# A change to a kernel

A Trainium2 kernel in raw Bass for eight cores. Each change is traced through the code before it is run; then its result is given, and at the end why.

## The inputs

From the reference program:

~~~python
D_MODEL = 1024
BATCH = 8
SEQ = 4096
DEPTH = 1
HEAD_DIM = 64
CONV_WIDTH = D_MODEL // 2
CONV_K = 3
LRU_WIDTH = D_MODEL
LRU_HEADS = LRU_WIDTH // HEAD_DIM
LRU_CONV_K = 4
LRU_C = 8.0
MIX_WIDTH = CONV_WIDTH + LRU_WIDTH
IN_COLS = 3 * CONV_WIDTH + 2 * LRU_WIDTH
D_FF = 4 * D_MODEL
EPS = 1e-6
def setup_inputs(seed: int = 0) -> dict:
    key = jax.random.key(seed)
    ks = jax.random.split(key, 20)
    L = DEPTH
    nrm = jax.random.normal
    x = nrm(ks[0], (BATCH, SEQ, D_MODEL), jnp.float32)
    norm_mix_g = 1.0 + 0.02 * nrm(ks[1], (L, D_MODEL), jnp.float32)
    w_in = nrm(ks[2], (L, D_MODEL, IN_COLS), jnp.float32) * D_MODEL ** -0.5
    conv_w = nrm(ks[3], (L, CONV_K, CONV_WIDTH), jnp.float32) * CONV_K ** -0.5
    rnn_conv_w = nrm(ks[4], (L, LRU_CONV_K, LRU_WIDTH), jnp.float32) * LRU_CONV_K ** -0.5
    rnn_conv_b = 0.01 * nrm(ks[5], (L, LRU_WIDTH), jnp.float32)
    w_a = nrm(ks[6], (L, LRU_HEADS, HEAD_DIM, HEAD_DIM), jnp.float32) * HEAD_DIM ** -0.5
    b_a = 0.01 * nrm(ks[7], (L, LRU_WIDTH), jnp.float32)
    w_x = nrm(ks[8], (L, LRU_HEADS, HEAD_DIM, HEAD_DIM), jnp.float32) * HEAD_DIM ** -0.5
    b_x = 0.01 * nrm(ks[9], (L, LRU_WIDTH), jnp.float32)
    a_c = jax.random.uniform(ks[10], (L, LRU_WIDTH), jnp.float32, 0.9, 0.999)
    s = a_c ** (1.0 / LRU_C)
    lru_lambda = jnp.log(s) - jnp.log1p(-s)
    g_norm_conv = 1.0 + 0.02 * nrm(ks[11], (L, CONV_WIDTH), jnp.float32)
    g_norm_rnn = 1.0 + 0.02 * nrm(ks[12], (L, LRU_WIDTH), jnp.float32)
    w_out = nrm(ks[13], (L, MIX_WIDTH, D_MODEL), jnp.float32) * MIX_WIDTH ** -0.5
    norm_mlp_g = 1.0 + 0.02 * nrm(ks[14], (L, D_MODEL), jnp.float32)
    w_mlp_in = nrm(ks[15], (L, D_MODEL, D_FF), jnp.float32) * D_MODEL ** -0.5
    w_mlp_out = nrm(ks[16], (L, D_FF, D_MODEL), jnp.float32) * D_FF ** -0.5
    final_norm_g = 1.0 + 0.02 * nrm(ks[17], (D_MODEL,), jnp.float32)
    return {"x": x, "norm_mix_g": norm_mix_g, "w_in": w_in, "conv_w": conv_w,
            "rnn_conv_w": rnn_conv_w, "rnn_conv_b": rnn_conv_b,
            "w_a": w_a, "b_a": b_a, "w_x": w_x, "b_x": b_x,
            "lru_lambda": lru_lambda, "g_norm_conv": g_norm_conv,
            "g_norm_rnn": g_norm_rnn, "w_out": w_out, "norm_mlp_g": norm_mlp_g,
            "w_mlp_in": w_mlp_in, "w_mlp_out": w_mlp_out,
            "final_norm_g": final_norm_g}
~~~

## The kernel

This version passes the check below. Parts that the changes do not touch are left out, as marked.

~~~python
import contextlib
import numpy as np
import concourse.bass as bass
import concourse.mybir as mybir
from concourse.bass_utils import run_bass_kernel_spmd
F32 = mybir.dt.float32
BF16 = mybir.dt.bfloat16
AF = mybir.ActivationFunctionType
ALU = mybir.AluOpType
AX = mybir.AxisListType
SEQ = 4096
D = 1024
T = 512
NC = SEQ // T
EPS = 1e-6
NMIX = 3
NMLP = 4
NXH, NACC, NTI, NSQ, NRT = 2, 3, 2, 2, 2
CONV12 = [(kind, i) for i in range(3) for kind in ("gc", "v", "gb")]
CONV12[8:] = [("gc", 3), ("gb", 2), ("v", 3), ("gb", 3)]
SEQ20 = [u for t in range(8) for u in (("xr", t), CONV12[t])] + CONV12[8:]
COLUMN = {"xr": 12, "gc": 4, "v": 8, "gb": 0}
ORDER28 = list(range(20, 28)) + [COLUMN[k] + i for k, i in SEQ20]
ORDER = [("gel", j) for j in range(8)] + SEQ20
POS = {u: n for n, u in enumerate(ORDER)}
POS_KINDS = ("gel", "xr", "gc", "v", "gb")
FIRST = [("xr", 0), ("gc", 0), ("xr", 1), ("v", 0)] + ORDER[0:4] + [("xr", 2), ("gb", 0)] + ORDER[4:8]
FIRST += [u for u in SEQ20 if u not in FIRST]
FIRST_CASTS = (2, 0, 3, 1, 4, 5, 6)
NTH = [{u: n for n, u in enumerate(FIRST)}] + [POS] * (NC - 1)
USED = [1 + max(NTH[0][u] for u in ORDER[4 * b:4 * b + 4]) for b in range(7)]
TURN = [(0, 1, 5, 6, 7)] + [(0, 1)] * (NC - 1)
PV_CW = 0
PV_RW = 12
PV_RB = 44
PV_BA = 52
PV_BX = 60
PV_LAM = 68
PV_GC = 76
PV_GR = 80
PV_GMIX = 88
PV_GMLP = 96
PV_GFIN = 104
NPV = 112
NBLK = 26
MLP_NEXT = {3: (4,), 7: (5,), 15: (6, 7)}
MLP_FREE = [16 * (n // 4) + (4, 8, 16, 16)[n % 4] for n in range(16)]
COST = {"W": 1.73, "xr": 1.73, "gc": 1.73, "v": 1.73, "gb": 1.73, "gel": 1.73, "gel0": 1.73, "wo": 2.6}
def pe_units(c):
    W = [("W", 0)]
    out = []
    for t in range(7):
        n = {1: 3, 4: 4}.get(t, 2)
        out += [("xr", t)] + n * W + [CONV12[t]] + (5 - n) * W
    out += [("xr", 7)] + W + [CONV12[7]] + W + [CONV12[8]] + W + CONV12[9:11] + 2 * W + CONV12[11:] + 8 * W
    for j in range(8):
        out += [("wo", j)] + W * (j < 4)
    out += 4 * W
    for j in range(8):
        out += [("gel", j)] + W
    assert out.count(W[0]) == 64
    if c == 0:
        out = [("gel0", i) if kind == "gel" else (kind, i) for kind, i in FIRST] + out[out.index(("wo", 0)):]
    units, n = [], 0
    for u in out:
        if u[0] == "W":
            if c > 0:
                units.append(("W", n))
            n += 1
        elif c < NC and (u[0] != "gel" or c + 1 < NC):
            units.append(u)
    return units
def program_order():
    ev = []
    def put(when, kind, c, i):
        ev.append((when, len(ev), kind, c, i))
    def gelu_unit(end, c, i):
        put(end - COST["gel"], "gel", c, i)
        put(end + 0.2, "gelu", c, i)
        if i % 4 == 3:
            put(end + 0.1, "ldM", c, i // 4)
    for m in range(4):
        put(-1.0, "ldX", 0, m)
    for k in range(8):
        put(0.8 * k, "sqA", 0, k)
        put(0.8 * k + 2.5, "ssA", 0, k)
        put(9.5 + 0.8 * k, "hnA", 0, k)
        put(56.0 + 0.7 * k, "gelu", 0, k)
    put(9.0, "rsA", 0, 0)
    for n in range(7):
        put(22.0 + 6.5 * n, "keepM", 0, FIRST_CASTS[n])
    for k in range(3):
        put(72.0 + 6.5 * k, "keepM", 0, 7 + k)
    base = 18.0
    for c in range(NC + 1):
        s = c - 1
        at = {}
        now = base
        for kind, i in pe_units(c):
            now += COST[kind]
            if c == 0 and kind == "xr" and i >= 3:
                now = max(now, at["xr", i - 1] + 8.0)
            elif c == 0 and kind == "wo" and i == 0:
                now = at["xr", 7] + 30.0
            at[kind, i] = now
        length = now - base
        if c == 0:
            for b in range(7):
                end = max(at["gel0" if kind == "gel" else kind, i] for kind, i in ORDER[4 * b:4 * b + 4])
                put(end + 0.05, "ldM", 0, b)
                if b >= 3:
                    put(end + 14.0, "keepW", 0, b - 3)
        for (kind, i), end in at.items():
            if kind in POS_KINDS and kind != "gel":
                put(end - COST[kind], kind, c, i)
                pos = POS[kind, i]
                if c > 0 and pos % 4 == 3:
                    put(end + 0.05, "ldM", c, pos // 4)
            if kind == "gel0":
                put(end - COST[kind], "gel", 0, i)
                put(end + 0.2, "gcp", 0, i)
            if kind == "W":
                put(end - COST["W"], "W", s, i)
                if i % 16 < 8:
                    put(end + 0.05, "relu", s, i)
                    put(end + 0.05, "z", s, i)
                else:
                    put(end + 0.05, "add", s, i)
                if i >= 56:
                    put(end + 0.05, "sqF", s, i - 56)
                    put(end + 3.6, "ssF", s, i - 56)
                if i % 16 in MLP_NEXT:
                    put(end + 0.1, "ldW", s, i)
                    for k in MLP_NEXT[i % 16]:
                        n = 4 * (i // 16) + k
                        if s == 0 and n < 16:
                            put(end + 9.0, "keepW", 0, n)
            elif kind == "gel":
                gelu_unit(end, c + 1, i)
            elif kind == "xr" and c == 0:
                put(end - 1.0, "pre", c, i)
                put(end + 0.2, "xh", c, i)
                put(end + 1.2, "his", c, i)
                put(end + 1.1, "taps", c, i)
                put(end + 3.6, "xrb", c, i)
                put(end + 5.6, "bd", c, i)
                u = end + 8.1
                if i:
                    u = max(u, u0 + 7.8)
                u0 = u
                put(u + 0.05, "exp1", c, i)
                put(u + 0.05, "ln1", c, i)
                put(u + 1.8, "exp2", c, i)
                put(u + 3.4, "ln2", c, i)
                put(u + 4.1, "st1", c, i)
                put(u + 5.6, "exp3", c, i)
                put(u + 5.4, "st2", c, i)
                put(u + 9.6, "hst", c, i)
                u = max(u, 54.0 + 1.3 * i)
                put(u + 9.7, "y", c, i)
                put(u + 10.3, "sqR", c, i)
                put(u + 12.8, "ssR", c, i)
                if i == 7:
                    put(u + 12.7, "rsR", c, 0)
                    for j in range(8):
                        put(u + 15.1 + 0.8 * j, "ysR", c, j)
                    for k in range(8):
                        put(u + 1.2 + 1.7 * k, "sqA", c + 1, k)
                        put(u + 3.4 + 1.7 * k, "ssA", c + 1, k)
                    put(u + 17.9, "rsA", c + 1, 0)
            elif kind == "xr":
                put(end - 1.0, "pre", c, i)
                put(end + 0.2, "xh", c, i)
                put(end + 1.2, "his", c, i)
                put(end + 1.1, "taps", c, i)
                put(end + 3.6, "xrb", c, i)
                put(end + 5.6, "bd", c, i)
                u = end + 8.1
                put(u + 0.05, "exp1", c, i)
# ... lines 180 to 184 left out
                put(u + 5.4, "st2", c, i)
                put(u + 9.6, "hst", c, i)
                put(u + 8.5, "y", c, i)
                put(u + 10.3, "sqR", c, i)
                put(u + 12.8, "ssR", c, i)
                if i == 7:
                    put(u + 12.7, "rsR", c, 0)
                    for j in range(8):
                        put(u + 15.1 + 0.8 * j, "ysR", c, j)
                    if c + 1 < NC:
                        for k in range(8):
                            put(end + 9.3 + 1.7 * k, "sqA", c + 1, k)
                            put(end + 11.5 + 1.7 * k, "ssA", c + 1, k)
                        put(end + 26.0, "rsA", c + 1, 0)
            elif kind == "gc":
                put(end + 0.5, "gcc", c, i)
            elif kind == "v":
                put(end - 0.05, "prA", c, i)
                put(end + 0.05, "cv", c, i)
                put(end + 1.5, "hsA", c, i)
                put(end + 3.4, "ctap", c, i)
            elif kind == "gb":
                put(end + 2.5, "cy", c, i)
                put(end + 3.4, "csq", c, i)
                if i == 3:
                    put(end + 4.8, "ssC", c, 0)
                    put(end + 5.8, "rsC", c, 0)
                    for j in range(4):
                        put(end + 7.4 + 0.8 * j, "ysC", c, j)
            elif kind == "wo":
                put(end - COST["wo"], "wo", c, i)
                put(end + 0.2, "woe", c, i)
                put(end + 1.1, "sqB", c, i)
                put(end + 2.6, "ssB", c, i)
                if c + 1 < NC:
                    put(end + 0.7, "hnA", c + 1, i)
                if i == 7:
                    put(end + 0.1, "ldO", c, 0)
                    put(end + 4.0, "rsB", c, 0)
                    for k in range(8):
                        put(end + 5.6 + 0.8 * k, "hnB", c, k)
        base += length
        if s >= 0:
            put(base + 4.0, "rsF", s, 0)
            for k in range(8):
                put(base + 5.6 + 0.9 * k, "fin", s, k)
                if k % 2:
                    put(base + 6.6 + 0.9 * k, "store", s, k // 2)
        for m in range(4):
            if c == 0:
                put(45.0 + m, "ldX", 1, m)
                put(base - 24.0 + m, "ldX", 2, m)
            elif c + 2 < NC:
                put(base + 20.0 + m, "ldX", c + 2, m)
    ev.sort()
    return [(kind, c, i) for _, _, kind, c, i in ev]
PLAN = program_order()
SQUARES = {"sqA": "ssA", "sqB": "ssB", "sqF": "ssF", "sqR": "ssR"}
SQ_NO = {(SQUARES[kind], c, i): n for n, (kind, c, i) in enumerate(p for p in PLAN if p[0] in SQUARES)}
assert list(SQ_NO) == [p for p in PLAN if p[0] in SQUARES.values()]
def build():
    nc = bass.Bass("TRN2", target_bir_lowering=False)
    x_d = nc.dram_tensor("x", [NC, 128, 8, T], F32, kind="ExternalInput").ap()
    wf_d = nc.dram_tensor("wf", [NBLK, 128, 4096], F32, kind="ExternalInput").ap()
    bd_d = nc.dram_tensor("bd", [128, 2048], F32, kind="ExternalInput").ap()
    pv_d = nc.dram_tensor("pv", [128, NPV], F32, kind="ExternalInput").ap()
    y_d = nc.dram_tensor("y", [NC, 128, 8, T], F32, kind="ExternalOutput").ap()
    ws_d = nc.dram_tensor("ws", [NBLK, 128, 4096], BF16, kind="Internal").ap()
    with contextlib.ExitStack() as es:
        def sb(name, shape, dt):
            return es.enter_context(nc.sbuf_tensor("s_" + name, shape, dt))
        def sem(name):
            return es.enter_context(nc.semaphore(name))
        mring = [sb(f"mring{i}", [128, 4096], BF16) for i in range(NMIX)]
        fring = [sb(f"fring{i}", [128, 4096], BF16) for i in range(NMLP)]
        X = [sb(f"x{b}", [128, 8, T], F32) for b in range(3)]
        zb = sb("z", [128, 8, T], BF16)
        hTa = sb("hTa", [128, 8, T], BF16)
        hTb = sb("hTb", [128, 8, T], BF16)
# ... lines 264 to 271 left out
        cvh = sb("cvh", [128, 516], F32)
        xrb = [sb(f"xrb{i}", [128, T], BF16) for i in range(2)]
        sq = [sb(f"sq{i}", [128, T], BF16) for i in range(NSQ)]
        rt = [sb(f"rt{i}", [128, T], F32) for i in range(NRT)]
        rsR = sb("rsR", [128, T], F32)
        rsA = rsF = sb("rsAF", [128, T], F32)
        rsB = rsC = sb("rsBC", [128, T], F32)
        bda = sb("bda", [128, 8, 128], BF16)
# ... lines 280 to 290 left out
        banks = [es.enter_context(nc.psum_tensor(f"bank{i}", [128, 512], F32)) for i in range(8)]
        bdst = gl[:, 0:4, :].rearrange("p a (b c) -> p (a b) c", c=128)
        d_pv, d_bd = sem("d_pv"), sem("d_bd")
        d_cast = [sem(f"d_cast{i}") for i in range(NBLK)]
        d_m1 = [sem(f"d_m1{i}") for i in range(10)]
        d_mr = [sem(f"d_mr{i}") for i in range(NMIX)]
        d_f1 = [sem(f"d_f1{i}") for i in range(NMLP)]
        d_fr = [sem(f"d_fr{i}") for i in range(NMLP)]
        d_x = [[sem(f"d_x{b}_{m}") for m in range(4)] for b in range(3)]
        d_y = [[sem(f"d_y{b}_{m}") for m in range(4)] for b in range(3)]
        g_set, v_set, a_set = sem("g_set"), sem("v_set"), sem("a_set")
        p_win, p_bd, p_ss, p_ssC, p_wo, p_W = sem("p_win"), sem("p_bd"), sem("p_ss"), sem("p_ssC"), sem("p_wo"), sem("p_W")
        a_sq, a_csq = sem("a_sq"), sem("a_csq")
        a_rsA, a_rsB, a_rsF, a_rsR, a_rsC = (sem("a_rs" + n) for n in "ABFRC")
        a_gel, a_xh, a_tap, a_xrb, a_lru = sem("a_gel"), sem("a_xh"), sem("a_tap"), sem("a_xrb"), sem("a_lru")
        a_gc, a_rl = sem("a_gc"), sem("a_rl")
        v_hnA, v_hnB, v_tap, v_st = sem("v_hnA"), sem("v_hnB"), sem("v_tap"), sem("v_st")
        v_cv, v_ct, v_cy, v_ysR, v_ysC = sem("v_cv"), sem("v_ct"), sem("v_cy"), sem("v_ysR"), sem("v_ysC")
        v_gcp, v_t0 = sem("v_gcp"), sem("v_t0")
        v_wo, v_add, v_fin = sem("v_wo"), sem("v_add"), sem("v_fin")
        g_pre, g_his, g_hst, g_y = sem("g_pre"), sem("g_his"), sem("g_hst"), sem("g_y")
        g_prA, g_hsA, g_z = sem("g_prA"), sem("g_hsA"), sem("g_z")
        def mix_in(n):
            if n < 3:
                return mring[n], d_m1[n], 16
            if n < 7:
                return fring[n - 3], d_m1[n], 16
            slot = (n - 7) % NMIX
            if n < 10:
                return mring[slot], d_m1[n], 16
            return mring[slot], d_mr[slot], 16 * ((n - 10) // NMIX + 1)
        def mlp_in(n):
            slot = n % NMLP
            if n < 16:
                return slot, d_f1[slot], 16 * (n // NMLP + 1)
            return slot, d_fr[slot], 16 * len(range(16 + (slot - 16) % NMLP, n + 1, NMLP))
        def relu_no(s, i):
            return 32 * s + 8 * (i // 16) + i % 8
        def lru_tiles(c, i):
            if c == 0:
                return X[2][:, i, :], X[2][:, i, :]
            return acc_t[(8 * c + i) % NACC][:], gl[:, i, :]
        def win_bank(c, n):
            return banks[TURN[c][n % len(TURN[c])]]
        with nc.Block() as block:
            @block.sync
            def _(e):
                def load_mix(n):
                    if n < 10 * NC:
                        blk = n % 10
                        e.wait_ge(d_cast[blk], 16)
                        tile, loaded, _ = mix_in(n)
                        e.dma_start(out=tile[:], in_=ws_d[blk]).then_inc(loaded, 16)
                def load_mlp(n):
                    if n < 16 * NC:
                        blk = 10 + n % 16
                        if n < 16 + NMLP:
                            e.wait_ge(d_cast[10 + n - NMLP], 16)
                        e.wait_ge(d_cast[blk], 16)
                        slot = n % NMLP
                        e.dma_start(out=fring[slot][:], in_=ws_d[blk]).then_inc(d_fr[slot], 16)
                def keep_mix(n):
                    tile, loaded, count = mix_in(n)
                    e.wait_ge(loaded, count)
                    e.dma_start(out=ws_d[n], in_=tile[:]).then_inc(d_cast[n], 16)
                def keep_mlp(n):
                    slot, loaded, count = mlp_in(n)
                    e.wait_ge(loaded, count)
                    e.dma_start(out=ws_d[10 + n], in_=fring[slot][:]).then_inc(d_cast[10 + n], 16)
                e.dma_start(out=pv[:], in_=pv_d).then_inc(d_pv, 16)
                for kind, c, i in PLAN:
                    if kind == "ldX":
                        if c >= 3:
                            e.wait_ge(d_y[c % 3][i], 16 * (c // 3))
                        if c == 2:
                            e.wait_ge(v_ysR, 8)
                        e.dma_start(out=X[c % 3][:, 2 * i:2 * i + 2, :], in_=x_d[c][:, 2 * i:2 * i + 2, :]).then_inc(d_x[c % 3][i], 16)
                        if c == 0 and i == 3:
                            e.dma_start(out=bdst, in_=bd_d.rearrange("p (a c) -> p a c", c=128)).then_inc(d_bd, 16)
                    elif kind == "ldM" and c > 0:
                        e.wait_ge(p_win, 28 * c + 4 * i + 4)
                        load_mix(10 * c + i + NMIX)
                    elif kind == "keepM":
                        keep_mix(i)
                    elif kind == "ldO":
                        e.wait_ge(p_wo, 8 * c + 8)
                        for k in range(3):
                            if c == 0:
                                e.wait_ge(d_cast[7 + k], 16)
                            load_mix(10 * c + 7 + k + NMIX)
                    elif kind == "ldW":
                        e.wait_ge(p_W, 64 * c + i + 1)
                        for k in MLP_NEXT[i % 16]:
                            n = 16 * c + 4 * (i // 16) + k
                            if n >= 16:
                                load_mlp(n)
                    elif kind == "keepW":
                        keep_mlp(i)
                    elif kind == "store":
                        e.wait_ge(v_fin, 8 * c + 2 * i + 2)
                        e.dma_start(out=y_d[c][:, 2 * i:2 * i + 2, :], in_=X[c % 3][:, 2 * i:2 * i + 2, :]).then_inc(d_y[c % 3][i], 16)
                for b in range(3):
                    for m in range(4):
                        e.wait_ge(d_y[b][m], 16 * len(range(b, NC, 3)))
            @block.tensor
            def _(e):
# ... lines 397 to 412 left out
                def add_square(bank, kind, c, i):
                    n = SQ_NO[kind, c, i]
                    e.wait_ge(a_sq, n + 1)
                    e.matmul(bank[:], lhsT=mean1024[:], rhs=sq[n % NSQ][:], start=(i == 0), stop=(i == 7)).then_inc(p_ss, 1)
                e.wait_ge(g_set, 1)
                for kind, c, i in PLAN:
# ... lines 419 to 439 left out
                    elif kind in POS_KINDS:
# ... lines 441 to 448 left out
                        elif c > 0:
                            e.wait_ge(v_wo, 8 * (c - 1) + 7 + n)
                        wv = tile[:].rearrange("p (k c) -> p k c", k=8)
                        k0 = pos % 4 * 128
# ... lines 453 to 455 left out
                    elif kind == "bd":
                        J = 8 * c + i
                        e.wait_ge(a_xrb, J + 1)
                        if i > 0:
                            e.wait_ge(a_lru, 9 * J - 7)
                        else:
                            e.wait_ge(a_rsA, 2 * c + 1)
                            if c == 0:
                                e.wait_ge(v_set, 6)
                            elif c == 1:
                                e.wait_ge(a_rsC, 1)
                            else:
                                e.wait_ge(a_rsF, 2 * (c - 2) + 1)
                        e.matmul(banks[2][:], lhsT=bda[:, i, :], rhs=xrb[i % 2][:], start=True, stop=True)
                        e.matmul(banks[3][:], lhsT=bdx[:, i, :], rhs=xrb[i % 2][:], start=True, stop=True).then_inc(p_bd, 1)
                    elif kind == "wo":
                        if i == 0:
                            for k in range(3):
                                _, loaded, count = mix_in(10 * c + 7 + k)
                                e.wait_ge(loaded, count)
                        if i < 2:
                            wait_taken_out(c, max(n for n in range(28) if TURN[c][n % len(TURN[c])] == i))
                        else:
                            e.wait_ge(v_wo, 8 * c + i - 1)
                        for k in range(12):
                            if i == 0 and k == 0:
                                e.wait_ge(v_ysC, 4 * c + 4)
                            elif i == 0 and k >= 4:
                                e.wait_ge(v_ysR, 8 * c + k - 3)
                            wv = mix_in(10 * c + 7 + k // 4)[0][:].rearrange("p (k c) -> p k c", k=4)
                            mm = e.matmul(banks[i % 2][:], lhsT=wv[:, k % 4, i * 128:(i + 1) * 128], rhs=ybf[:, k, :], start=(k == 0), stop=(k == 11))
                        mm.then_inc(p_wo, 1)
                    elif kind == "W":
                        q, g = i // 16, i % 16
                        u = 64 * c + i
                        if u < 3:
                            wait_taken_out(0, max(n for n in range(28) if TURN[0][n % 5] == 5 + u))
                        else:
                            s3, i3 = (u - 3) // 64, (u - 3) % 64
                            if i3 % 16 < 8:
                                e.wait_ge(a_rl, relu_no(s3, i3) + 1)
                            else:
                                e.wait_ge(v_add, relu_no(s3, i3) + 1)
                        bank = banks[5 + u % 3]
                        if g < 8:
                            slot, loaded, count = mlp_in(16 * c + 4 * q + g // 4)
                            if g % 4 == 0:
                                e.wait_ge(loaded, count)
                            if i == 0:
                                e.wait_ge(v_hnB, 8 * c + 8)
                            wv = fring[slot][:].rearrange("p (k c) -> p k c", k=8)
                            f0 = g % 4 * 128
                            for k in range(8):
                                mm = e.matmul(bank[:], lhsT=wv[:, k, f0:f0 + 128], rhs=hTb[:, k, :], start=(k == 0), stop=(k == 7))
                        else:
                            j = g - 8
                            if g == 8:
                                for k in (2, 3):
                                    slot, loaded, count = mlp_in(16 * c + 4 * q + k)
                                    e.wait_ge(loaded, count)
                            for f in range(8):
                                if g == 8:
                                    e.wait_ge(g_z, 32 * c + 8 * q + f + 1)
                                slot = (16 * c + 4 * q + 2 + f // 4) % NMLP
                                wv = fring[slot][:].rearrange("p (k c) -> p k c", k=4)
                                mm = e.matmul(bank[:], lhsT=wv[:, f % 4, j * 128:(j + 1) * 128], rhs=zb[:, f, :], start=(f == 0), stop=(f == 7))
                        mm.then_inc(p_W, 1)
            @block.scalar
            def _(e):
                def act(out, in_, func, **kw):
                    return e.activation(out=out, in_=in_, func=func, **kw)
                def square(kind, c, i, src):
                    n = SQ_NO[SQUARES[kind], c, i]
                    if n >= NSQ:
                        e.wait_ge(p_ss, n + 1 - NSQ)
                    act(sq[n % NSQ][:], src, AF.Square).then_inc(a_sq, 1)
                def rsqrt(rs, bank, done, c, scale=1.0):
                    act(rs[:], bank[:], AF.Ln, bias=EPS, scale=scale).then_inc(done, 1)
                    e.wait_ge(done, 2 * c + 1)
                    act(rs[:], rs[:], AF.Exp, scale=-0.5).then_inc(done, 1)
# ... lines 536 to 539 left out
                for kind, c, i in PLAN:
                    if kind == "sqA":
                        e.wait_ge(d_x[c % 3][i // 2], 16 * (c // 3 + 1))
                        square(kind, c, i, X[c % 3][:, i, :])
                    elif kind == "sqB":
                        e.wait_ge(v_wo, 8 * c + i + 1)
                        square(kind, c, i, X[c % 3][:, i, :])
                    elif kind == "sqF":
                        e.wait_ge(v_add, 32 * c + 24 + i + 1)
                        square(kind, c, i, X[c % 3][:, i, :])
                    elif kind == "sqR":
                        e.wait_ge(g_y, 8 * c + i + 1)
                        square(kind, c, i, lru_tiles(c, i)[1])
                    elif kind == "csq":
# ... lines 554 to 556 left out
                        act(ybf[:, i, :], yc[:, i, :], AF.Square).then_inc(a_csq, 1)
                    elif kind == "rsA":
                        e.wait_ge(p_ss, SQ_NO["ssA", c, 7] + 1)
                        if c >= 3:
                            e.wait_ge(v_fin, 8 * (c - 2))
                        elif c > 0:
                            e.wait_ge(v_hnA, 8 * c)
# ... lines 564 to 568 left out
                    elif kind == "rsF":
                        e.wait_ge(p_ss, SQ_NO["ssF", c, 7] + 1)
                        e.wait_ge(v_hnA, 8 * min(c + 3, NC))
                        if c > 0:
                            e.wait_ge(v_fin, 8 * c)
                        rsqrt(rsF, banks[2], a_rsF, c)
                    elif kind == "rsR":
                        e.wait_ge(p_ss, SQ_NO["ssR", c, 7] + 1)
                        if c > 0:
                            e.wait_ge(v_ysR, 8 * c)
# ... lines 579 to 595 left out
                    elif kind == "xh":
                        J = 8 * c + i
# ... lines 598 to 609 left out
                    elif kind == "xrb":
                        J = 8 * c + i
                        e.wait_ge(v_tap, 3 * J + 3)
                        if J >= 2:
                            e.wait_ge(p_bd, J - 1)
                        act(xrb[i % 2][:], lru_tiles(c, i)[0], AF.Copy).then_inc(a_xrb, 1)
                    elif kind == "exp1":
                        J = 8 * c + i
# ... lines 618 to 622 left out
                    elif kind == "ln1":
                        J = 8 * c + i
# ... lines 625 to 629 left out
                    elif kind == "exp2":
                        J = 8 * c + i
# ... lines 632 to 637 left out
                    elif kind == "ln2":
                        J = 8 * c + i
# ... lines 640 to 642 left out
                    elif kind == "exp3":
                        J = 8 * c + i
                        ti = ti_t[i % NTI][:]
                        e.wait_ge(v_st, 3 * J + 1)
                        act(ti, ti, AF.Exp).then_inc(a_lru, 1)
                    elif kind == "gcc":
                        I = 4 * c + i
                        n = NTH[c]["gc", i]
                        e.wait_ge(p_win, 28 * c + n + 1)
                        if c > 0:
                            e.wait_ge(v_ysC, 4 * (c - 1) + i + 1)
                        act(yc[:, i, :], win_bank(c, n)[:], AF.Copy).then_inc(a_gc, 1)
                    elif kind == "relu":
                        n = relu_no(c, i)
                        e.wait_ge(p_W, 64 * c + i + 1)
                        if n >= NRT:
                            e.wait_ge(g_z, n + 1 - NRT)
                        act(rt[n % NRT][:], banks[5 + (64 * c + i) % 3][:], AF.Relu).then_inc(a_rl, 1)
            @block.vector
            def _(e):
                def stt(out, in0, scalar, in1, op0, op1):
                    return e.scalar_tensor_tensor(out=out, in0=in0, scalar=scalar, in1=in1, op0=op0, op1=op1)
                def times(out, in_, k):
                    return e.tensor_scalar(out=out, in0=in_, scalar1=k, scalar2=None, op0=ALU.mult)
                e.wait_ge(d_pv, 16)
                times(nba[:], pv[:, PV_BA:PV_BA + 8], -1.0).then_inc(v_set, 1)
# ... lines 669 to 672 left out
                e.wait_ge(d_bd, 16)
                for k, bd in enumerate((bda, bdx)):
                    e.tensor_copy(out=bd[:], in_=bdst[:, 8 * k:8 * k + 8, :]).then_inc(v_set, 1)
                for kind, c, i in PLAN:
                    xs = X[c % 3][:, i % 8, :]
                    if kind == "hnA":
                        e.wait_ge(a_rsA, 2 * c + 2)
                        if c > 0 and i == 0:
                            e.wait_ge(p_win, 28 * c)
                        stt(hTa[:, i, :], xs, pv[:, PV_GMIX + i:PV_GMIX + i + 1], rsA[:], ALU.mult, ALU.mult).then_inc(v_hnA, 1)
                    elif kind == "gcp":
                        n = NTH[0]["gel", i]
                        e.wait_ge(p_win, n + 1)
                        e.tensor_copy(out=gl[:, i, :], in_=win_bank(0, n)[:]).then_inc(v_gcp, 1)
                    elif kind == "taps":
                        J = 8 * c + i
                        xh, acc = xh_t[i % NXH], lru_tiles(c, i)[0]
                        if c == 0:
                            e.wait_ge(a_xh, i + 1)
                            e.tensor_scalar(out=acc, in0=xh[:, 3:515], scalar1=pv[:, PV_RW + 24 + i:PV_RW + 25 + i],
                                            scalar2=pv[:, PV_RB + i:PV_RB + i + 1], op0=ALU.mult, op1=ALU.add).then_inc(v_t0, 1)
                            e.wait_ge(v_t0, i + 1)
                        else:
                            e.wait_ge(a_tap, 8 * (c - 1) + i + 1)
                        e.wait_ge(g_pre, J + 1)
                        for n, k in enumerate((2, 1, 0)):
                            if n:
                                e.wait_ge(v_tap, 3 * J + n)
                            stt(acc, xh[:, k:k + T], pv[:, PV_RW + k * 8 + i:PV_RW + k * 8 + i + 1], acc, ALU.mult, ALU.add).then_inc(v_tap, 1)
                    elif kind == "st1":
                        J = 8 * c + i
                        ti = ti_t[i % NTI][:]
                        e.wait_ge(a_lru, 9 * J + 8)
                        stt(ti, tr_t[i % NTI][:], 0.5, ti, ALU.mult, ALU.subtract).then_inc(v_st, 1)
                    elif kind == "st2":
                        J = 8 * c + i
                        ti, acc = ti_t[i % NTI][:], lru_tiles(c, i)[0]
                        e.wait_ge(a_lru, 9 * J + 9)
                        e.tensor_tensor(out=ti, in0=ti, in1=acc, op=ALU.mult).then_inc(v_st, 1)
                        e.wait_ge(v_st, 3 * J + 2)
                        if c > 0:
                            e.wait_ge(g_hst, J - 7)
                        e.tensor_tensor_scan(out=acc, data0=a_t[i % NTI][:], data1=ti, initial=hstate[:, i:i + 1],
                                             op0=ALU.mult, op1=ALU.add).then_inc(v_st, 1)
                    elif kind == "ysR":
                        e.wait_ge(a_rsR, 2 * c + 2)
                        if c > 0 and i == 0:
                            e.wait_ge(p_wo, 8 * c)
                        stt(ybf[:, 4 + i, :], lru_tiles(c, i)[1], pv[:, PV_GR + i:PV_GR + i + 1], rsR[:], ALU.mult, ALU.mult).then_inc(v_ysR, 1)
                    elif kind == "cv":
                        I = 4 * c + i
# ... lines 724 to 726 left out
                        if I > 0:
                            e.wait_ge(g_hsA, I)
                            e.wait_ge(v_ct, 3 * I)
                        e.tensor_tensor(out=cvh[:, 2:514], in0=win_bank(c, n)[:], in1=yc[:, i, :], op=ALU.mult).then_inc(v_cv, 1)
                    elif kind == "ctap":
                        I = 4 * c + i
                        y = yc[:, i, :]
                        cw = [pv[:, PV_CW + k * 4 + i:PV_CW + k * 4 + i + 1] for k in range(3)]
                        e.wait_ge(v_cv, I + 1)
                        e.wait_ge(g_prA, I + 1)
                        times(y, cvh[:, 2:514], cw[2]).then_inc(v_ct, 1)
                        e.wait_ge(v_ct, 3 * I + 1)
                        stt(y, cvh[:, 1:513], cw[1], y, ALU.mult, ALU.add).then_inc(v_ct, 1)
                        e.wait_ge(v_ct, 3 * I + 2)
                        stt(y, cvh[:, 0:512], cw[0], y, ALU.mult, ALU.add).then_inc(v_ct, 1)
                    elif kind == "cy":
                        I = 4 * c + i
                        n = NTH[c]["gb", i]
                        e.wait_ge(p_win, 28 * c + n + 1)
                        e.wait_ge(v_ct, 3 * I + 3)
                        e.tensor_tensor(out=yc[:, i, :], in0=win_bank(c, n)[:], in1=yc[:, i, :], op=ALU.mult).then_inc(v_cy, 1)
                    elif kind == "ysC":
                        e.wait_ge(a_rsC, 2 * c + 2)
                        if c > 0 and i == 0:
                            e.wait_ge(p_wo, 8 * c)
                        stt(ybf[:, i, :], yc[:, i, :], pv[:, PV_GC + i:PV_GC + i + 1], rsC[:], ALU.mult, ALU.mult).then_inc(v_ysC, 1)
                    elif kind == "woe":
                        e.wait_ge(p_wo, 8 * c + i + 1)
                        e.tensor_tensor(out=xs, in0=banks[i % 2][:], in1=xs, op=ALU.add).then_inc(v_wo, 1)
                    elif kind == "hnB":
                        e.wait_ge(a_rsB, 2 * c + 2)
                        if c > 0 and i == 0:
                            e.wait_ge(p_W, 64 * (c - 1) + 56)
                        stt(hTb[:, i, :], xs, pv[:, PV_GMLP + i:PV_GMLP + i + 1], rsB[:], ALU.mult, ALU.mult).then_inc(v_hnB, 1)
                    elif kind == "add":
                        n = relu_no(c, i)
                        e.wait_ge(p_W, 64 * c + i + 1)
                        if i >= 16:
                            e.wait_ge(v_add, n - 7)
                        e.tensor_tensor(out=xs, in0=banks[5 + (64 * c + i) % 3][:], in1=xs, op=ALU.add).then_inc(v_add, 1)
                    elif kind == "fin":
                        e.wait_ge(a_rsF, 2 * c + 2)
                        stt(xs, xs, pv[:, PV_GFIN + i:PV_GFIN + i + 1], rsF[:], ALU.mult, ALU.mult).then_inc(v_fin, 1)
            @block.gpsimd
            def _(e):
                def first_mix(n):
                    tile, loaded, _ = mix_in(n)
                    if n >= 7:
                        e.wait_ge(p_win, USED[n - 7])
                        e.wait_ge(d_cast[n - 7], 16)
                    e.dma_start(out=tile[:], in_=wf_d[n]).then_inc(loaded, 16)
                def first_mlp(n):
                    if n < NMLP:
                        e.wait_ge(p_win, USED[n + 3])
                        e.wait_ge(d_cast[n + 3], 16)
                    else:
                        e.wait_ge(p_W, MLP_FREE[n - NMLP])
                        e.wait_ge(d_cast[10 + n - NMLP], 16)
                    slot = n % NMLP
                    e.dma_start(out=fring[slot][:], in_=wf_d[10 + n]).then_inc(d_f1[slot], 16)
                e.memset(mean1024[:], 1.0 / 1024).then_inc(g_set, 1)
                e.wait_ge(d_x[0][3], 16)
                for n in FIRST_CASTS:
                    first_mix(n)
                e.memset(histA[:], 0.0).then_inc(g_set, 1)
# ... lines 792 to 794 left out
                for kind, c, i in PLAN:
                    J, I = 8 * c + i, 4 * c + i
# ... lines 797 to 802 left out
                    elif kind == "his":
                        e.wait_ge(a_xh, J + 1)
                        e.wait_ge(g_pre, J + 1)
                        e.tensor_copy(out=histB[:, i, :], in_=xh_t[i % NXH][:, 512:515]).then_inc(g_his, 1)
                    elif kind == "ldM" and c == 0:
                        if i < 3:
                            first_mix(7 + i)
                        else:
                            first_mlp(i - 3)
                    elif kind == "ldW" and c == 0:
                        for k in MLP_NEXT[i % 16]:
                            if 4 * (i // 16) + k < 16:
                                first_mlp(4 * (i // 16) + k)
                    elif kind == "hst":
                        e.wait_ge(v_st, 3 * J + 3)
                        e.tensor_copy(out=hstate[:, i:i + 1], in_=lru_tiles(c, i)[0][:, T - 1:T]).then_inc(g_hst, 1)
                    elif kind == "y":
# ... lines 820 to 822 left out
                        if c == 0:
                            e.wait_ge(g_hst, i + 1)
                        e.tensor_tensor(out=product, in0=acc, in1=gl[:, i, :], op=ALU.mult).then_inc(g_y, 1)
                    elif kind == "prA":
                        if I > 0:
                            e.wait_ge(v_ct, 3 * I)
                        if c > 0:
                            e.wait_ge(g_hsA, I - 3)
                        e.tensor_copy(out=cvh[:, 0:2], in_=histA[:, i, :]).then_inc(g_prA, 1)
                    elif kind == "hsA":
                        e.wait_ge(v_cv, I + 1)
                        e.wait_ge(g_prA, I + 1)
                        e.tensor_copy(out=histA[:, i, :], in_=cvh[:, 512:514]).then_inc(g_hsA, 1)
                    elif kind == "z":
                        n = relu_no(c, i)
                        e.wait_ge(a_rl, n + 1)
                        e.tensor_tensor(out=zb[:, i % 8, :], in0=rt[n % NRT][:], in1=rt[n % NRT][:], op=ALU.mult).then_inc(g_z, 1)
    return nc
def _pack_params(conv_w, rnn_conv_w, rnn_conv_b, b_a, b_x, lru_lambda, g_norm_conv, g_norm_rnn,
                 g_mix, g_mlp, g_fin):
    def cols(v):
        return np.ascontiguousarray(v.reshape(-1, 128).T)
    parts = []
    parts.append(np.concatenate([cols(conv_w[0, k]) for k in range(3)], axis=1))
    parts.append(np.concatenate([cols(rnn_conv_w[0, k]) for k in range(4)], axis=1))
    for v in (rnn_conv_b[0], b_a[0], b_x[0], lru_lambda[0], g_norm_conv[0], g_norm_rnn[0],
              g_mix[0], g_mlp[0], g_fin):
        parts.append(cols(v))
    pv = np.ascontiguousarray(np.concatenate(parts, axis=1).astype(np.float32))
    assert pv.shape == (128, NPV), pv.shape
    return pv
# ... lines 854 to 869 left out
def _block_diagonal(w_a, w_x):
    out = np.zeros((128, 2, 8, 128), np.float32)
    for i, w in enumerate((w_a, w_x)):
        for h in range(2):
            out[64 * h:64 * h + 64, i, :, 64 * h:64 * h + 64] = w[h::2].transpose(1, 0, 2)
    return out.reshape(128, 2048)
def _by_channel(x):
    return np.ascontiguousarray(x.reshape(NC, T, 8, 128).transpose(0, 3, 2, 1))
def _by_token(y):
    return np.ascontiguousarray(y.transpose(0, 3, 2, 1)).reshape(SEQ, D)
# ... lines 880 to 895 left out
~~~

## The check

Each version is built for the chip and then run in the instruction-level simulator with its race detector on. The run must end, and the outputs must be finite and agree with the reference within bounds. A version can fail by a data race, a semaphore race, a deadlock, NaN or inf, wrong values, a read of memory that it has not written, or a refusal by the build. The simulator fills memory that was never written with NaN and refuses most reads of bytes that still belong to an earlier tile.

## Change 1, to the kernel above

~~~diff
--- before.py
+++ after.py
@@ -24,9 +24,8 @@
 ORDER = [("gel", j) for j in range(8)] + SEQ20
 POS = {u: n for n, u in enumerate(ORDER)}
 POS_KINDS = ("gel", "xr", "gc", "v", "gb")
-FIRST = [("xr", 0), ("gc", 0), ("xr", 1), ("v", 0)] + ORDER[0:4] + [("xr", 2), ("gb", 0)] + ORDER[4:8]
-FIRST += [u for u in SEQ20 if u not in FIRST]
-FIRST_CASTS = (2, 0, 3, 1, 4, 5, 6)
+FIRST = ORDER[8:16] + ORDER[0:4] + ORDER[16:20] + ORDER[4:8] + ORDER[20:28]
+FIRST_CASTS = (2, 3, 0, 4, 1, 5, 6)
 NTH = [{u: n for n, u in enumerate(FIRST)}] + [POS] * (NC - 1)
 USED = [1 + max(NTH[0][u] for u in ORDER[4 * b:4 * b + 4]) for b in range(7)]
 TURN = [(0, 1, 5, 6, 7)] + [(0, 1)] * (NC - 1)
@@ -85,31 +84,28 @@
         put(0.8 * k, "sqA", 0, k)
         put(0.8 * k + 2.5, "ssA", 0, k)
         put(9.5 + 0.8 * k, "hnA", 0, k)
-        put(56.0 + 0.7 * k, "gelu", 0, k)
+        put(72.0 + 0.7 * k, "gelu", 0, k)
     put(9.0, "rsA", 0, 0)
     for n in range(7):
-        put(22.0 + 6.5 * n, "keepM", 0, FIRST_CASTS[n])
+        put((24.0, 37.0, 50.0, 60.0, 64.0, 68.0, 72.0)[n], "keepM", 0, (2, 0, 1, 3, 4, 5, 6)[n])
     for k in range(3):
-        put(72.0 + 6.5 * k, "keepM", 0, 7 + k)
-    base = 18.0
+        put(90.0 + 6.5 * k, "keepM", 0, 7 + k)
+    base = 22.0
     for c in range(NC + 1):
         s = c - 1
         at = {}
         now = base
         for kind, i in pe_units(c):
             now += COST[kind]
-            if c == 0 and kind == "xr" and i >= 3:
-                now = max(now, at["xr", i - 1] + 8.0)
-            elif c == 0 and kind == "wo" and i == 0:
-                now = at["xr", 7] + 30.0
+            if c == 0 and kind == "wo" and i == 0:
+                now = base + 94.0
             at[kind, i] = now
         length = now - base
         if c == 0:
             for b in range(7):
-                end = max(at["gel0" if kind == "gel" else kind, i] for kind, i in ORDER[4 * b:4 * b + 4])
-                put(end + 0.05, "ldM", 0, b)
+                put((56.0, 66.0, 42.0, 78.0, 84.0, 90.0, 96.0)[b], "ldM", 0, b)
                 if b >= 3:
-                    put(end + 14.0, "keepW", 0, b - 3)
+                    put(96.0 + 8.0 * (b - 3), "keepW", 0, b - 3)
         for (kind, i), end in at.items():
             if kind in POS_KINDS and kind != "gel":
                 put(end - COST[kind], kind, c, i)
@@ -142,12 +138,9 @@
                 put(end + 0.2, "xh", c, i)
                 put(end + 1.2, "his", c, i)
                 put(end + 1.1, "taps", c, i)
-                put(end + 3.6, "xrb", c, i)
-                put(end + 5.6, "bd", c, i)
-                u = end + 8.1
-                if i:
-                    u = max(u, u0 + 7.8)
-                u0 = u
+                u = 32.0 + 7.4 * i + 7.6 * (i >= 6)
+                put(u - 3.5, "xrb", c, i)
+                put(u - 1.5, "bd", c, i)
                 put(u + 0.05, "exp1", c, i)
                 put(u + 0.05, "ln1", c, i)
                 put(u + 1.8, "exp2", c, i)
@@ -155,19 +148,19 @@
                 put(u + 4.1, "st1", c, i)
                 put(u + 5.6, "exp3", c, i)
                 put(u + 5.4, "st2", c, i)
-                put(u + 9.6, "hst", c, i)
-                u = max(u, 54.0 + 1.3 * i)
-                put(u + 9.7, "y", c, i)
+                put(u + 9.0, "hst", c, i)
+                u = max(u, 70.0 + 1.4 * i)
+                put(u + 9.1, "y", c, i)
                 put(u + 10.3, "sqR", c, i)
-                put(u + 12.8, "ssR", c, i)
+                put(u + 12.3, "ssR", c, i)
                 if i == 7:
                     put(u + 12.7, "rsR", c, 0)
                     for j in range(8):
                         put(u + 15.1 + 0.8 * j, "ysR", c, j)
                     for k in range(8):
-                        put(u + 1.2 + 1.7 * k, "sqA", c + 1, k)
-                        put(u + 3.4 + 1.7 * k, "ssA", c + 1, k)
-                    put(u + 17.9, "rsA", c + 1, 0)
+                        put(u + 13.5 + 0.9 * k, "sqA", c + 1, k)
+                        put(u + 15.5 + 0.9 * k, "ssA", c + 1, k)
+                    put(u + 23.5, "rsA", c + 1, 0)
             elif kind == "xr":
                 put(end - 1.0, "pre", c, i)
                 put(end + 0.2, "xh", c, i)
@@ -207,6 +200,8 @@
                 put(end + 2.5, "cy", c, i)
                 put(end + 3.4, "csq", c, i)
                 if i == 3:
+                    if c == 0:
+                        end = 89.0
                     put(end + 4.8, "ssC", c, 0)
                     put(end + 5.8, "rsC", c, 0)
                     for j in range(4):
@@ -232,7 +227,7 @@
                     put(base + 6.6 + 0.9 * k, "store", s, k // 2)
         for m in range(4):
             if c == 0:
-                put(45.0 + m, "ldX", 1, m)
+                put(70.0 + 0.2 * m, "ldX", 1, m)
                 put(base - 24.0 + m, "ldX", 2, m)
             elif c + 2 < NC:
                 put(base + 20.0 + m, "ldX", c + 2, m)
@@ -307,9 +302,9 @@
         v_hnA, v_hnB, v_tap, v_st = sem("v_hnA"), sem("v_hnB"), sem("v_tap"), sem("v_st")
         v_cv, v_ct, v_cy, v_ysR, v_ysC = sem("v_cv"), sem("v_ct"), sem("v_cy"), sem("v_ysR"), sem("v_ysC")
         v_gcp, v_t0 = sem("v_gcp"), sem("v_t0")
-        v_wo, v_add, v_fin = sem("v_wo"), sem("v_add"), sem("v_fin")
+        v_wo, v_z, v_add, v_fin = sem("v_wo"), sem("v_z"), sem("v_add"), sem("v_fin")
         g_pre, g_his, g_hst, g_y = sem("g_pre"), sem("g_his"), sem("g_hst"), sem("g_y")
-        g_prA, g_hsA, g_z = sem("g_prA"), sem("g_hsA"), sem("g_z")
+        g_prA, g_hsA = sem("g_prA"), sem("g_hsA")
         def mix_in(n):
             if n < 3:
                 return mring[n], d_m1[n], 16
@@ -324,7 +319,7 @@
             if n < 16:
                 return slot, d_f1[slot], 16 * (n // NMLP + 1)
             return slot, d_fr[slot], 16 * len(range(16 + (slot - 16) % NMLP, n + 1, NMLP))
-        def relu_no(s, i):
+        def ffn_no(s, i):
             return 32 * s + 8 * (i // 16) + i % 8
         def lru_tiles(c, i):
             if c == 0:
@@ -493,9 +488,9 @@
                         else:
                             s3, i3 = (u - 3) // 64, (u - 3) % 64
                             if i3 % 16 < 8:
-                                e.wait_ge(a_rl, relu_no(s3, i3) + 1)
+                                e.wait_ge(a_rl, ffn_no(s3, i3) + 1)
                             else:
-                                e.wait_ge(v_add, relu_no(s3, i3) + 1)
+                                e.wait_ge(v_add, ffn_no(s3, i3) + 1)
                         bank = banks[5 + u % 3]
                         if g < 8:
                             slot, loaded, count = mlp_in(16 * c + 4 * q + g // 4)
@@ -515,7 +510,7 @@
                                     e.wait_ge(loaded, count)
                             for f in range(8):
                                 if g == 8:
-                                    e.wait_ge(g_z, 32 * c + 8 * q + f + 1)
+                                    e.wait_ge(v_z, 32 * c + 8 * q + f + 1)
                                 slot = (16 * c + 4 * q + 2 + f // 4) % NMLP
                                 wv = fring[slot][:].rearrange("p (k c) -> p k c", k=4)
                                 mm = e.matmul(bank[:], lhsT=wv[:, f % 4, j * 128:(j + 1) * 128], rhs=zb[:, f, :], start=(f == 0), stop=(f == 7))
@@ -653,10 +648,10 @@
                             e.wait_ge(v_ysC, 4 * (c - 1) + i + 1)
                         act(yc[:, i, :], win_bank(c, n)[:], AF.Copy).then_inc(a_gc, 1)
                     elif kind == "relu":
-                        n = relu_no(c, i)
+                        n = ffn_no(c, i)
                         e.wait_ge(p_W, 64 * c + i + 1)
                         if n >= NRT:
-                            e.wait_ge(g_z, n + 1 - NRT)
+                            e.wait_ge(v_z, n + 1 - NRT)
                         act(rt[n % NRT][:], banks[5 + (64 * c + i) % 3][:], AF.Relu).then_inc(a_rl, 1)
             @block.vector
             def _(e):
@@ -758,8 +753,12 @@
                         if c > 0 and i == 0:
                             e.wait_ge(p_W, 64 * (c - 1) + 56)
                         stt(hTb[:, i, :], xs, pv[:, PV_GMLP + i:PV_GMLP + i + 1], rsB[:], ALU.mult, ALU.mult).then_inc(v_hnB, 1)
+                    elif kind == "z":
+                        n = ffn_no(c, i)
+                        e.wait_ge(a_rl, n + 1)
+                        e.tensor_tensor(out=zb[:, i % 8, :], in0=rt[n % NRT][:], in1=rt[n % NRT][:], op=ALU.mult).then_inc(v_z, 1)
                     elif kind == "add":
-                        n = relu_no(c, i)
+                        n = ffn_no(c, i)
                         e.wait_ge(p_W, 64 * c + i + 1)
                         if i >= 16:
                             e.wait_ge(v_add, n - 7)
@@ -833,10 +832,6 @@
                         e.wait_ge(v_cv, I + 1)
                         e.wait_ge(g_prA, I + 1)
                         e.tensor_copy(out=histA[:, i, :], in_=cvh[:, 512:514]).then_inc(g_hsA, 1)
-                    elif kind == "z":
-                        n = relu_no(c, i)
-                        e.wait_ge(a_rl, n + 1)
-                        e.tensor_tensor(out=zb[:, i % 8, :], in0=rt[n % NRT][:], in1=rt[n % NRT][:], op=ALU.mult).then_inc(g_z, 1)
     return nc
 def _pack_params(conv_w, rnn_conv_w, rnn_conv_b, b_a, b_x, lru_lambda, g_norm_conv, g_norm_rnn,
                  g_mix, g_mlp, g_fin):
~~~

### Trace

1. The diff, in order.
 - `FIRST`, `FIRST_CASTS`: chunk 0 unit order and weight cast order; through `NTH` and `USED` they reach bank turns and slot release.
 - Prologue times: `gelu` 72+, `keepM` times and order, base 22.
 - Chunk 0 loop: the 8.0 spacing of xr is gone, `wo` 0 ends at base+94, `ldM` and `keepW` get fixed times.
 - Chunk 0 LRU: `u = 32.0 + 7.4 * i + 7.6 * (i >= 6)`; `xrb`, `bd`, `hst`, `y`, `ssR` and chunk 1's `sqA/ssA/rsA` move.
 - `ssC`, `rsC`, `ysC` of chunk 0 are counted from 89.0; `ldX` 1 goes to 70.
 - `g_z` becomes `v_z`, `relu_no` becomes `ffn_no`; `z` moves from gpsimd to vector (`rt`, `zb`).

2. Unit indices. `SEQ20` is xr0 gc0 xr1 v0 xr2 gb0 xr3 gc1 xr4 v1 xr5 gb1 xr6 gc2 xr7 v2 gc3 gb2 v3 gb3. `FIRST` is therefore blocks 2, 3, 0, 4, 1, 5, 6, with 28 units, each once. `USED` = [12, 20, 4, 8, 16, 24, 28]. `FIRST_CASTS` lists all seven blocks in the same order. Consistent.

3. Weight slots. `first_mix(7)` reuses mring[0] after `p_win` 12 and `d_cast[0]`; 8 waits 20 and cast 1; 9 waits 4 and cast 2. `first_mlp(0..3)` wait 8, 16, 24, 28 and casts 3 to 6. Each threshold is the last reader of that slot's block, and the keep DMA is the other reader. No early overwrite.

4. Could the sync and gpsimd queues block each other? gpsimd meets `ldM` as b2 at 42, b0 at 56, b1 at 66, b3 at 78, then 84, 90, 96. sync keeps 2, 0, 1, 3, 4, 5, 6 at 24, 37, 50, 60, 64, 68, 72; these need only the seven unconditional initial casts. Keeps 7, 8, 9 at 90, 96.5, 103 need the loads queued at 56, 66, 42. `keepW` 0 to 3 at 96, 104, 112, 120 need loads from 78 to 96. Every such wait points backwards in `PLAN`. `p_win` 12 by b0 at 56: unit 11 ends at 42.76; `p_win` 20 by 66: unit 19 ends at 56.6; 28 by 96: 70.44. No cycle.

5. PE units against bank release. Unit n uses bank n%5 of (0,1,5,6,7); `wait_taken_out` and part of the unit code are not printed. The takers by plan time: unit 5 gb0 starts 30.65 and `cy` is at 34.88, unit 10 starts 39.3. Unit 8 gel0 ends 37.57, `gcp` at 37.77, unit 13 starts 44.49. Unit 17 gel5 ends 53.14, `gcp` 53.34, unit 22 starts 60.06. Unit 22, xr7, is taken at 61.99, unit 27 starts 68.71. gel units come in order 0 to 7, as do each of the other kinds, so counters still match indices. Backward waits.

6. The taps now run ahead of the gates. Is an accumulator or `xh` overwritten? In chunk 0 `lru_tiles` gives `X[2][:, i, :]`, one per i, so acc is not recycled. `xh_t` has two slots; the `xh` waits are left out, but its printed readers, `taps` at xr end+1.1 and `his` at end+1.2, precede the reuse two xr later (at least 6.92 later, as xr0 to xr2). Their order on the queues is kept; the unseen waits are untouched.

7. The gate chain. xr7 `taps` is at 62.89; u is 32, 39.4, 46.8, 54.2, 61.6, 69, 84, 91.4. `xrb` = u-3.5: 28.5 for i=0 after `taps` 24.83; 87.9 for i=7. `bd` 0 at 30.5, 7 at 89.9. `bd` waits `a_lru` 9J-7, that is the first two of the previous tile's nine, queued at u+0.05 of J-1, and 7.4 exceeds the 1.55 needed. `exp3` of J at u+5.6 precedes `exp1` of J+1 at u+7.45, so the running count of nine per tile is not interleaved. `xrb` slot i%2 waits `p_bd` J-1. `exp3` waits `st1` at u+4.1, `st2` waits `exp3`; different queues, and `st2` is the only forward reference (5.4 against 5.6). Vector then waits for ACT, whose ops before `exp3` need only `st1`, already past. No cycle.

8. `hst`, `y`, `sqR`. `y` waits `g_hst` i+1: i=0 has `hst` 41.0, `y` 79.1; i=6 has 93.0 and 93.1; i=7 has 100.4 and 100.5. Same queue, right order. `gelu` 0 to 7 at 72 to 76.9 come after the last `gcp` at 56.8 and before `y`. `bdst` lies in `gl[:, 0:4]`; its copies lead the vector program before any `gcp`.

9. Squares. `sqR` 7 at 101.7, `ssR` 7 at 103.7; `sqA` of chunk 1 from 104.9 by 0.9, `ssA` from 106.9; `sqB` from 117.1. Squares and sums have the same order, so the module assert holds. `sqA` k+2 at +1.8 waits `ssA` k at +2.0: forward by 0.2, but of the squares PE's `ssA` k needs only `sqA` k. `rsR` 104.1, `ysR` 106.5 to 112.1, `rsA` 114.9, `hnA` from 116.7. `wo` 0 starts at 113.4, after `ysR` and after `ysC` (96.4 to 98.8).

10. Do `ssC` and the gates collide in PSUM? `bd` writes banks 2 and 3, and chunk 1's `bd` waits on `a_rsC`, so `ssC` appears to use one of them. `ssC` at 93.8 follows `bd` 7 at 89.9 and `exp1`/`ln1` 7 at 91.45, which keeps the old sequence. `rsC` at 94.8 now precedes `exp3` 7 at 97.0. If `ssC` waited for all nine LRU steps, that would be a cycle; its wait is not printed. `bd` itself treats the banks as free after two steps, so nothing printed asks for nine. `ssA` and `ssR` used to overlap `ssC`, hence lie elsewhere or now run more serially. `csq` (73.84 for i=3) keeps its time, since `end = 89.0` follows it.

11. X loads. `ldX` 1 at 70 precedes `sqA` 1 at 104.9. Base after chunk 0 is 22+94+18.2+13.84 = 148.04; `ldX` 2 at 124.04 waits `v_ysR` 8, the last reader of the borrowed X[2]. `ldO` at 134.3 waits casts 7 to 9, already queued.

12. `z` on vector. `relu` n waits `v_z` n-1, which is `z` n-2; `z` n waits `a_rl` n+1; `relu` precedes `z` in `PLAN`. First: n=0, no slot wait, `a_rl` 1. Middle: n=8 is i=16; its `relu` waited `p_W` 17, past all 16 units of quarter 0, and the Trainium skill states matmuls complete in program order, so `zb[0]`'s readers are done. Last: n=255 waits `a_rl` 256 and gives `v_z` 256; PE's largest wait is 32·7+24+8 = 256. `v_z` has one incrementing queue. Inputs are both fp32 SBUF `rt`, output bf16 SBUF: legal for VectorE, same quadrant. The PE bank release uses `a_rl`, unaffected. No printed use of `g_z` or `relu_no` remains.

13. Could `z` close a cycle on vector? Preceding vector items in `PLAN` need earlier PE or ACT work, and some need earlier Pool work (`g_pre`, `g_prA`, `g_hsA`, `g_hst`); `relu` n+2 waits `z` n, earlier in `PLAN`. `add` i waits `p_W`, whose PE waits on `v_z` are earlier too. No.

14. Weighing. No printed step gives a fault. The riskiest new access is `z` overwriting `zb` from vector, closed by `e.wait_ge(a_rl, n + 1)` behind `p_W`; the residual doubt is the unprinted `ssC` wait against the earlier `rsC`, which could only mean deadlock. The forecast is a pass.

Verdict before the run: it passes the check (chance of passing: 85 in 100).

### Result

The version passed the check.

## Why change 1 passed

A near version deadlocked:

~~~text
DeadlockException: Deadlock detected!
simulate(): machine quiescent with 5 timeline(s) still parked — deadlock:
  Core 0: PL waits for SP, SP waits for PL.
  Core 0: PL is stuck at I-16859 (EventSemaphore, just before kernel.py:784): d_cast3 (Sem105) is 0 and must be >= 16. SP I-67 (DMACopy, kernel.py:349) would add 16, but comes 11 instructions after I-56, where SP is stuck.
  Core 0: SP is stuck at I-56 (EventSemaphore, just before kernel.py:353): d_f10 (Sem141) is 0 and must be >= 16. PL I-16860 (DMACopy, kernel.py:784) would add 16, but comes 1 instruction after I-16859, where PL is stuck; 3 more instructions would add to it.
[cut]
~~~

From that version to this one:

~~~diff
--- before.py
+++ after.py
@@ -88,5 +88,5 @@
     put(9.0, "rsA", 0, 0)
     for n in range(7):
-        put((24.0, 37.0, 50.0, 75.0, 78.0, 81.0, 84.0)[n], "keepM", 0, (2, 0, 1, 3, 4, 5, 6)[n])
+        put((24.0, 37.0, 50.0, 60.0, 64.0, 68.0, 72.0)[n], "keepM", 0, (2, 0, 1, 3, 4, 5, 6)[n])
     for k in range(3):
         put(90.0 + 6.5 * k, "keepM", 0, 7 + k)
@@ -99,13 +99,12 @@
             now += COST[kind]
             if c == 0 and kind == "wo" and i == 0:
-                now = base + 88.0
+                now = base + 94.0
             at[kind, i] = now
         length = now - base
         if c == 0:
             for b in range(7):
-                end = max(at["gel0" if kind == "gel" else kind, i] for kind, i in ORDER[4 * b:4 * b + 4])
-                put(end + 0.05, "ldM", 0, b)
+                put((56.0, 66.0, 42.0, 78.0, 84.0, 90.0, 96.0)[b], "ldM", 0, b)
                 if b >= 3:
-                    put(end + 14.0, "keepW", 0, b - 3)
+                    put(96.0 + 8.0 * (b - 3), "keepW", 0, b - 3)
         for (kind, i), end in at.items():
             if kind in POS_KINDS and kind != "gel":
@@ -202,4 +201,6 @@
                 put(end + 3.4, "csq", c, i)
                 if i == 3:
+                    if c == 0:
+                        end = 89.0
                     put(end + 4.8, "ssC", c, 0)
                     put(end + 5.8, "rsC", c, 0)
~~~

The easiest place to break is the handshake between the SP and Pool queues over `fring[0]`. Pool's `first_mlp(0)` runs `e.wait_ge(d_cast[n + 3], 16)`, so it needs `keepM` 3. SP's `keep_mlp(0)` waits for the `d_f1` count that `first_mlp(0)` produces. SP must therefore queue `keepM` 3 ahead of `keepW` 0.

In the near version block 3 is units 4 to 7, ending at 22 + 8·1.73 = 35.84. `ldM` 3 fell at 35.89 and `put(end + 14.0, "keepW", 0, b - 3)` put `keepW` 0 at 49.84, but `keepM` 3 stood at 75. SP parked on `d_f10` = 0 with the DMA for `d_cast3` 11 instructions behind it. Pool parked on `d_cast3` = 0, one instruction before the DMA that feeds `d_f10`. The message names both sides. The diff also moves `wo` 0 and the `ssC` group, and neither enters this ring of waits.

This version has `keepM` 3 to 6 at 60, 64, 68, 72, `ldM` 3 to 6 at 78 to 96 and `keepW` at 96 to 120. `keepM` 7, 8, 9 at 90, 96.5, 103 need loads queued at 56, 66, 42. Each wait points to an earlier `PLAN` entry.

The rule comes from code and message: each queue runs in order, so a wait must not depend on an increment queued behind it in a ring of such waits. The pass is a simulator result; no chip run is shown.

The trace in hindsight. The forecast was right. Step 4 decided it, with step 3 supplying the casts: keeps 3 to 6 need only the unconditional loads, and each `keepW` comes after its load. Its times recount correctly.

One statement in step 7 is false. Step 7 says "ACT, whose ops before `exp3` need only `st1`"; ACT's queue before `exp3` also holds `xrb`, with `e.wait_ge(v_tap, 3 * J + 3)`, and `gcc`, with a `p_win` wait. Those waits are met by entries already queued earlier, so the finding stands. Step 13's "need earlier PE or ACT work" passes over step 7's own forward reference, in which `st2` stands before the `exp3` it waits for. A `relu` between the two on ACT would need its own `p_W` unit and the `z` two units back, both already queued, so no cycle follows there either.

Step 14 ranks `z` as riskiest, while the neighbouring run broke in step 4's handshake. Steps 5, 6 and 10 rested partly on left-out waits. The pass settles for the simulator the doubt in step 10 about `ssC` against the earlier `rsC`.

To carry over. When a change retimes a static plan that fixes queue order, list for each pair of queues the waits in both directions, and check that every cast or store awaited by a slot's reload is queued before the first wait on that reload.
